# A change to a kernel

A Trainium2 kernel in Tile for eight cores. Each change is traced through the code before it is run; then its result is given, and at the end why.

## The inputs

From the reference program:

~~~python
D_MODEL = 1024
BATCH = 1
SEQ = 128
DEPTH = 2
DEC_BATCH = 1
DEC_SEQ = 1024
PAST_LEN = 128
GRID_W = 64
N_EVEN = (DEPTH + 1) // 2
N_ODD = DEPTH // 2
CONV_CH = D_MODEL // 2
FOURIER_CH = D_MODEL - CONV_CH
FOURIER_GROUPS = 4
FOURIER_GROUP_CH = FOURIER_CH // FOURIER_GROUPS
SSM_GROUP_CH = 16
SSM_GROUPS = D_MODEL // SSM_GROUP_CH
SSM_STATE = 64
D_FF = ((8 * D_MODEL + 3 * 256 - 1) // (3 * 256)) * 256
N_MOD = 6
RMS_EPS = 1e-6
LAMBDA_RE_MAX = -1e-4
kernel_name = 'bidir_conv_fourier_s5_prefix_dit'
_drawn_inputs = setup_float32
def setup_float32(seed: int = 0) -> dict:
    key = jax.random.key(0)
    ks = jax.random.split(key, 24)
    f32 = jnp.float32
    def nrm(k, shape, s):
        return s * jax.random.normal(k, shape, f32)
    G, P, Hg = SSM_GROUPS, SSM_STATE, SSM_GROUP_CH
    lam_shape = (N_ODD, 2, G, P)
    return {
        'x_prompt': nrm(ks[0], (BATCH, SEQ, D_MODEL), 1.0),
        'x_sample': nrm(ks[1], (DEC_BATCH, DEC_SEQ, D_MODEL), 1.0),
        'state_ssm': nrm(ks[2], (DEC_BATCH, N_ODD, 2, G, P, 2), 0.5),
        'c': nrm(ks[3], (DEC_BATCH, D_MODEL), 1.0),
        'c_ctx': nrm(ks[4], (D_MODEL,), 1.0),
        'w_ada': nrm(ks[5], (DEPTH, D_MODEL, N_MOD * D_MODEL), 0.5 * D_MODEL ** -0.5),
        'b_ada': nrm(ks[6], (DEPTH, N_MOD * D_MODEL), 0.02),
        'norm1_g': 1.0 + nrm(ks[7], (DEPTH, D_MODEL), 0.02),
        'norm2_g': 1.0 + nrm(ks[8], (DEPTH, D_MODEL), 0.02),
        'final_g': 1.0 + nrm(ks[9], (D_MODEL,), 0.02),
        'w_in_mix': nrm(ks[10], (N_EVEN, D_MODEL, 3 * CONV_CH + FOURIER_CH), D_MODEL ** -0.5),
        'w_conv': nrm(ks[11], (N_EVEN, 3, CONV_CH), 3 ** -0.5),
        'w_out_mix': nrm(ks[12], (N_EVEN, CONV_CH + FOURIER_CH, D_MODEL), (CONV_CH + FOURIER_CH) ** -0.5),
        'ssm_lambda_re': -0.5 + nrm(ks[13], lam_shape, 0.01),
        'ssm_lambda_im': math.pi * jnp.arange(P, dtype=f32) + nrm(ks[14], lam_shape, 0.01),
        'ssm_log_step': jax.random.uniform(ks[15], (N_ODD, 2, G), f32, math.log(1e-3), math.log(1e-1)),
        'ssm_b_re': nrm(ks[16], (N_ODD, 2, G, P, Hg), (2 * Hg) ** -0.5),
        'ssm_b_im': nrm(ks[17], (N_ODD, 2, G, P, Hg), (2 * Hg) ** -0.5),
        'ssm_c_re': nrm(ks[18], (N_ODD, 2, G, Hg, P), (2 * P) ** -0.5),
        'ssm_c_im': nrm(ks[19], (N_ODD, 2, G, Hg, P), (2 * P) ** -0.5),
        'ssm_d': nrm(ks[20], (N_ODD, D_MODEL), 1.0),
        'w_glu': nrm(ks[21], (N_ODD, D_MODEL, 2 * D_MODEL), D_MODEL ** -0.5),
        'w_ffn_in': nrm(ks[22], (DEPTH, D_MODEL, 2 * D_FF), D_MODEL ** -0.5),
        'w_ffn_out': nrm(ks[23], (DEPTH, D_FF, D_MODEL), D_FF ** -0.5),
    }
def setup_float32(seed=0):
    import zlib
    import numpy as np
    out = dict(_drawn_inputs(seed))
    spreads = {}
    factors = {'norm1_g': 2.916,
     'norm2_g': 7.542,
     'final_g': 8.098,
     'ssm_lambda_re': 20.704,
     'ssm_c_re': 21.6,
     'state_ssm': 8.0,
     'ssm_c_im': 8.0}
    for name, (base, spread) in spreads.items():
        noise = np.random.default_rng([zlib.crc32(name.encode()), seed]).standard_normal(out[name].shape)
        drawn = base * np.exp(spread * noise) if base else spread * noise
        out[name] = __import__('jax').numpy.asarray(drawn.astype(out[name].dtype))
    for name, factor in factors.items():
        out[name] = (out[name] * factor).astype(out[name].dtype)
    return out
def setup_inputs():
    return {k: jnp.asarray(v).astype(jnp.bfloat16) for k, v in setup_float32(0).items()}
~~~

## The kernel

This version passes the check below. Parts that the changes do not touch are left out, as marked.

~~~python
import math
import numpy as np
import ml_dtypes
from concourse import mybir
import concourse.bass as bass
BF = mybir.dt.bfloat16
F32 = mybir.dt.float32
A = mybir.AluOpType
AF = mybir.ActivationFunctionType
GROUPS = [list(range(8))]
ALL = ("core_a", "core_b", "hbm")
T = 16
NI = 73
DFF = 2816
NT = 144
# ... lines 16 to 28 left out
def _consts():
# ... lines 30 to 43 left out
    ang = 2 * np.pi * np.outer(n, n) / 128
    out["cs"] = (np.concatenate([np.cos(ang), np.sin(ang)], 1) / math.sqrt(128)).astype(b16)
    L = 1024
# ... lines 47 to 49 left out
    for hf in range(2):
# ... lines 51 to 70 left out
    mt = np.zeros((2, 32 + NI), np.float32)
# ... lines 72 to 88 left out
    out["cf"] = np.concatenate([np.eye(128), ip[0], ip[1], sg, np.broadcast_to(mt.reshape(1, -1), (128, 2 * (32 + NI)))], 1).astype(np.float32)
    return out
def kernel(tc, ins, outs):
    nc = tc.nc
    V, S, GP, PE, SY = nc.vector, nc.scalar, nc.gpsimd, nc.tensor, nc.sync
    C = {k: nc.inline_tensor(v, name="cst_" + k) for k, v in _consts().items()}
    pid = SY.partition_id()
    par = pid % 2
    from contextlib import ExitStack
    es = ExitStack()
    P = es.enter_context(tc.sbuf_pool(name="main", bufs=1))
    PM = es.enter_context(tc.psum_pool(name="pmm", bufs=4))
    PA = es.enter_context(tc.psum_pool(name="pacc", bufs=2))
    PB = es.enter_context(tc.psum_pool(name="pbg", bufs=2))
    W = es.enter_context(tc.sbuf_pool(name="wts", bufs=1))
    LS = ExitStack()
    L = LS.enter_context(tc.sbuf_pool(name="late", bufs=1))
    TP = ExitStack()
    Q_ = TP.enter_context(tc.sbuf_pool(name="s5tmp", bufs=1))
    ET = mybir.EngineType
    MS = ExitStack()
    MS.enter_context(tc.manual_schedule(engines={ET.SP, ET.PE, ET.DVE, ET.Activation, ET.Pool}))
    NRING = 5
    def ring():
        return W.tile([128, 8, 768], BF, name="rg", tag="rg", bufs=NRING)
    def wl(dst, src, parts=4):
# ... lines 115 to 117 left out
        for k in range(0, n, st):
            e = min(n, k + st)
            SY.dma_start(out=dst[:, k:e, :], in_=v[:, k:e, :])
    scr = nc.dram_tensor("gate_scr", [16, 2], BF)
    gates = [0]
    def gate(ap):
        SY.dma_start(out=scr[gates[0]:gates[0] + 1, 0:ap.shape[1]], in_=ap)
# ... lines 125 to 129 left out
    def bgp():
        return PB.tile([128, 512], F32, name="bg", tag="bg")
    def mat(o, l, r, st, sp):
        PE.matmul(o, lhsT=l, rhs=r, start=st, stop=sp)
    def ld(shape, dt, name, src, eng=None, pool=None, **kw):
        t = (pool or P).tile(shape, dt, name=name)
        (eng or SY).dma_start(out=t[:], in_=src, **kw)
        return t
# ... lines 138 to 140 left out
    SY.dma_start(out=cvec[0:8, :], in_=ins["c_ctx"][:].rearrange("(k p) -> k p", p=128))
    SY.dma_start(out=cvec[8:16, :], in_=c2(ins["c"][:, :]))
    ident = ld([128, 128], BF, "ident", C["ident"][:, :], eng=S)
    wada = ring()
    wl(wada[:, :, 0:256], ins["w_ada"][0, :, bass.ds(pid * 256, 256)], 2)
    E = ExitStack()
    EP = E.enter_context(tc.sbuf_pool(name="early", bufs=1, side="right"))
    xs = ld([128, 1024], BF, "xs", ins["x_sample"][0, :, :], eng=S, pool=EP)
    xp = ld([128, 1024], BF, "xp", ins["x_prompt"][0, :, :], eng=S, pool=EP)
    selt = P.tile([128, 18], BF, name="selt")
    SY.dma_start(out=selt[:], in_=C["sel"][bass.ds(pid, 1), :, :].rearrange("a p f -> p (a f)"))
    rowsB = ld([96, 128], BF, "rowsB", c2(ins["b_ada"][:, :]), eng=GP)
    GP.dma_start(out=rowsA[16:32, :], in_=c2(ins["norm1_g"][:, :]))
# ... lines 154 to 159 stand in the diff
    V.memset(ones[:], 1.0)
    V.memset(rowsA[0:16, :], 0.0)
    epsb = P.tile([128, 1], F32, name="epsb")
# ... lines 163 to 168 stand in the diff
            (0, 2): (wB, 512), (2, 2): (wC, 0), (1, 2): (wC, 256)}
    def load_in(keys):
        for c, m in keys:
            t, o = w_in[(c, m)]
            wl(t[:, :, o:o + 256], wi[:, c * 512 + m * 128:c * 512 + m * 128 + 256], 2)
# ... lines 174 to 176 left out
    cb = ld([128, 128 + 128 + 256 + 112 + 1024], BF, "cb", C["cb"][:, :])
    ij, cs, zwin = cb[:, 0:256], cb[:, 256:512], cb[:, 512:]
    SY.dma_start(out=maskb[:], in_=C["mask"][bass.ds(pid, 1), :].broadcast_to([128, 18]))
    SY.dma_start(out=psg[:], in_=C["psg"][bass.ds(par, 1), :].rearrange("a p -> p a"))
    pt = mm()
    ptb = pt[:].bitcast(BF)
# ... lines 183 to 188 stand in the diff
        ps = mm()
        for b in range(nb):
            for k in range(8):
                mat(ps[:, 2 * b:2 * b + 2], wt[:, k, o + b * 128:o + (b + 1) * 128], sv[:, k, :], k == 0, k == 7)
        return ps
    def gather(dst, src, pat):
        with tc.collective(replica_groups=GROUPS, shared_outs=[dst[:]], sems=1) as cc:
            inc = cc.remote_dma_broadcast_einops(dst[:], src[:], remote_sem=cc.sems[0], repeat=pat)
            cc.wait_inc(cc.sems[0], inc, acquire=[dst[:]])
# ... lines 198 to 203 stand in the diff
    for cs_i in range(2):
        SY.dma_start(out=seqt[:, :, cs_i, :], in_=C["seqt"][:, cs_i, bass.ds(par, 1), :].rearrange("(s p) a m -> p s (a m)", p=128))
# ... lines 206 to 212 stand in the diff
        PE.transpose(ptb[:, 0:68], rowsA[0:68, :], ident[0:68, 0:68])
        vecs = P.tile([128, 68], F32, name="vecs")
        V.tensor_copy(vecs[:], ptb[:, 0:68])
        pt = mm()
        ptb = pt[:].bitcast(BF)
        PE.transpose(ptb[:, 0:96], rowsB[:, :], ident[0:96, 0:96])
# ... lines 219 to 221 left out
    bc2 = lambda a, n: a.unsqueeze(2).broadcast_to([128, n, 2])
    def mk_gs(l, j, g, name):
        t = P.tile([128, 8, 2], F32, name=name)
        b = l * 48 + j * 8
        V.tensor_scalar(t[:], modT[:, b:b + 8, :], 1.0, None, A.add)
# ... lines 227 to 232 left out
    for k0 in range(0, 8, 3):
        n = min(3, 8 - k0)
        ps = mm()
        for j in range(n):
            k = k0 + j
            mat(ps[:, j * 146:j * 146 + 128], xs[:, k * 128:(k + 1) * 128], ident[:], True, True)
            mat(ps[:, j * 146 + 128:(j + 1) * 146], xp[:, k * 128:(k + 1) * 128], selt[:], True, True)
# ... lines 240 to 245 left out
    def square(x, k0, k1, n, eng):
# ... lines 247 to 249 left out
        if eng is S:
# ... lines 251 to 255 left out
    def rstd(n):
        sq = sqs["t"]
        ps = acc()
        for k in range(8):
            mat(ps[:, 0:n], ones[:], sq[:, k, 0:n], k == 0, k == 7)
# ... lines 261 to 266 stand in the diff
    def norm_b(xn, n, gs, sh, h, k):
        V.tensor_scalar(h[:, k, 0:128], xn[:, k, 0:128], gs[:, k, 1:2], sh[:, k, 1:2], A.mult, A.add)
        S.activation(h[:, k, 128:n], xn[:, k, 128:n], AF.Identity, bias=sh[:, k, 0:1], scale=gs[:, k, 0:1])
    def xnt():
        return P.tile([128, 8, 146], BF, name="xn", tag="xn")
    def ht(n, name):
        return P.tile([128, 8, n], BF, name=name, tag="h" if n == NT else "h0")
    def normed(x, n, gs, sh, name):
        rs = rstd(n)
        xn, h = xnt(), ht(n, name)
        for k in range(0, 8, 2):
            norm_a(x, n, rs, xn, k)
# ... lines 279 to 291 left out
    V.tensor_tensor(modT[:, 0:16, :], mr0[:].rearrange("p r (b v) -> p (r b) v", v=2), bc2(bada[:, 0:16], 16), A.add)
# ... lines 293 to 298 left out
    def proj(c, m0, n):
        ps = mm()
        wt, o = w_in[(c, m0)]
        for j in range(n):
            for k in range(8):
                mat(ps[:, j * 146:(j + 1) * 146], wt[:, k, o + j * 128:o + (j + 1) * 128], h[:, k, :], k == 0, k == 7)
        return ps[:, 0:n * 146].rearrange("p (a b) -> p a b", b=146)
    pf = [mm() for _ in range(4)]
    for k in range(8):
        for m in range(4):
            mat(pf[m][:, 0:146], wA[:, k, m * 128:(m + 1) * 128], h[:, k, :], k == 0, k == 7)
# ... lines 310 to 312 left out
    for m0 in (0, 2):
        ps2 = mm()
        ps3 = mm()
        for j in range(2):
            mat(ps2[:, j * 256:(j + 1) * 256], fT[:, m0 + j, 0:128], cs[:], True, True)
            mat(ps3[0:16, j * 256:(j + 1) * 256], fT[:, m0 + j, 128:NT], cs[:], True, True)
# ... lines 319 to 324 left out
    def a2a(pairs, shared):
        with tc.collective(replica_groups=GROUPS, shared_outs=[s[:] for s in shared], sems=1) as cc:
            inc = 0
            for d, s in pairs:
                inc += cc.remote_dma_broadcast_einops(d, s, remote_sem=cc.sems[0], rearrange="R p S f -> S p R f")
# ... lines 330 to 355 stand in the diff
    pS = EP.tile([128, 4, 2, 66], BF, name="pS")
    pP = EP.tile([128, 4, 18], BF, name="pP")
    GP.memset(pS[:], 0.0)
    gp = EP.tile([128, 4, 146], BF, name="gp")
    gq = EP.tile([128, 4, NT], BF, name="gq")
    yc = EP.tile([128, 4, NT], BF, name="yc")
    def conv_half(m0):
# ... lines 363 to 370 left out
        V.tensor_tensor(pP[:, sl, :], pP[:, sl, :], maskb[:].unsqueeze(1).broadcast_to([128, 2, 18]), A.mult)
# ... lines 372 to 374 left out
        for m in range(m0, m0 + 2):
            ysm = yc[:, m, 0:128].rearrange("p (r t) -> p r t", t=64)
            V.tensor_scalar(ysm, pS[:, m, :, 0:64], wcv[:, m:m + 1], None, A.mult)
            V.scalar_tensor_tensor(ysm, pS[:, m, :, 1:65], wcv[:, 4 + m:5 + m], ysm, A.mult, A.add)
            V.scalar_tensor_tensor(ysm, pS[:, m, :, 2:66], wcv[:, 8 + m:9 + m], ysm, A.mult, A.add)
            ysm = yc[:, m, 128:NT]
            V.tensor_scalar(ysm, pP[:, m, 0:16], wcv[:, m:m + 1], None, A.mult)
            V.scalar_tensor_tensor(ysm, pP[:, m, 1:17], wcv[:, 4 + m:5 + m], ysm, A.mult, A.add)
# ... lines 383 to 395 stand in the diff
            mat(psf[:, :], ff[:, s, cs_i * 128:(cs_i + 1) * 128], seqt[:, s, cs_i, :], s == 0 and cs_i == 0, s == 3 and cs_i == 1)
    psp = acc()
    for s in range(8):
        for cs_i in range(2):
            mat(psp[:, 0:64], frp[:, s, cs_i * 128:(cs_i + 1) * 128], prmt[:, s, cs_i, :], s == 0 and cs_i == 0, s == 7 and cs_i == 1)
# ... lines 401 to 406 left out
    wl(wout[:, :, :], ins["w_out_mix"][0, :, 0:768], 8)
    wl(wC[:, :, 512:768], ins["w_out_mix"][0, :, 768:1024], 2)
    yrx = EP.tile([128, 8, 72], BF, name="yrx")
    with tc.collective(replica_groups=GROUPS, shared_outs=[mr1[:], yrx[:]], sems=2) as cc:
        i1 = cc.remote_dma_broadcast_einops(mr1[:], ms1[:], remote_sem=cc.sems[0], repeat="R p f -> S p R f")
        i2 = cc.remote_dma_broadcast_einops(yrx[:], ysend[:], remote_sem=cc.sems[1], rearrange="R p S f -> S p R f")
# ... lines 413 to 418 stand in the diff
        V.tensor_copy(yf[:, q, 0:128].rearrange("p (m h) -> p h m", h=2), yv[:, q, :, 0:64])
    V.tensor_copy(yf[:, :, 128:NT].rearrange("p q (m h) -> p q h m", h=2), yv[:, :, :, 64:72])
    def put_mod(src, nb, b0):
        V.tensor_tensor(modT[:, b0:b0 + 8 * nb, :].rearrange("p (r b) v -> p r b v", b=nb),
                        src[:].rearrange("p r (b v) -> p r b v", v=2),
# ... lines 424 to 429 stand in the diff
    x1 = P.tile([128, 8, NT], F32, name="x1", tag="x", bufs=2)
    for k0 in range(0, 8, 3):
        n = min(3, 8 - k0)
        ps = acc()
        for j in range(n):
            for k in range(8):
                src = yc[:, k, :] if k < 4 else yf[:, k - 4, :]
                mat(ps[:, j * NT:(j + 1) * NT], (wout if k0 + j < 6 else wC)[:, k, ((k0 + j) * 128 if k0 + j < 6 else (k0 + j - 2) * 128):((k0 + j) * 128 if k0 + j < 6 else (k0 + j - 2) * 128) + 128], src, k == 0, k == 7)
# ... lines 438 to 440 left out
    E.close()
    def ffn_weights(l, extra=None):
        g, u = [], []
        for c in range(8):
            n = 384 if c < 7 else 128
            t = ring()
            wl(t[:, :, 0:n], ins["w_ffn_in"][l, :, c * 384:c * 384 + n], 4 if c < 7 else 1)
            wl(t[:, :, 384:384 + n], ins["w_ffn_in"][l, :, DFF + c * 384:DFF + c * 384 + n], 4 if c < 7 else 1)
            g.append(t)
        wo = []
        for q in range(4):
            t = ring()[:].rearrange("p a b -> p (a b)")[:, 0:22 * 256].rearrange("p (k c) -> p k c", c=256)
            wl(t, ins["w_ffn_out"][l, :, q * 256:(q + 1) * 256], 7)
# ... lines 454 to 457 left out
    def swiglu(h, wts, xo, g2, hook=None):
        gi, wo = wts
        mid = P.tile([128, 22, NT], BF, name="mid", tag="mid")
        for c in range(8):
            n = 3 if c < 7 else 1
            pg, pu = mm(), mm()
            for k in range(8 if c == 0 else 0):
                for pp, o in ((pg, 0), (pu, 384)):
                    mat(pp[:, 0:NT], gi[c][:, k, o:o + 128], h[:, k, :], k == 0, k == 7)
            for pp, o in ((pg, 0), (pu, 384)):
                for j in range(1 if c == 0 else 0, n):
                    for k in range(8):
                        mat(pp[:, j * NT:(j + 1) * NT], gi[c][:, k, o + j * 128:o + (j + 1) * 128], h[:, k, :], k == 0, k == 7)
            sg = P.tile([128, 432], BF, name="sg", tag="sg", bufs=2)
# ... lines 472 to 475 left out
        xn = P.tile([128, 8, NT], F32, name="xn_", tag="x", bufs=2)
        for k0 in range(0, 8, 2):
            n = 2
            ps = acc()
            for j in range(n):
                for k in range(22):
                    mat(ps[:, j * NT:(j + 1) * NT], wo[k0 // 2][:, k, j * 128:(j + 1) * 128], mid[:, k, :], k == 0, k == 21)
# ... lines 483 to 489 left out
    def load_a2():
        wa2[0] = ring()
        wl(wa2[0][:], ins["w_ada"][1, :, bass.ds(pid * 768, 768)], 8)
    gsx = {}
    def ada1():
# ... lines 495 to 498 left out
        gather(mr2, ms2, "R p f -> S p R f")
        put_mod(mr2, 6, 48)
        gsx[1] = mk_gs(1, 1, n1g[1], "gs11")
        gsx[2] = mk_gs(1, 4, n2g[1], "gs21")
    X5 = {}
    def prep_gen():
# ... lines 505 to 582 stand in the diff
        pbb = pb[:].bitcast(BF)
        for d in range(2):
            PE.transpose(pbb[:, d * 128:(d + 1) * 128], ct[:, d, 0:2, :].rearrange("q c p -> q (c p)"), ident[:])
            PE.transpose(pbb[:, 256 + d * 128:256 + (d + 1) * 128], ct[:, d, 1:3, :].rearrange("q c p -> q (c p)"), ident[:])
        V.tensor_scalar(bX[:].rearrange("p g d h -> p d g h"), pbb[:, 0:256].rearrange("p (d g h) -> p d g h", d=2, g=8), sgn[:], None, A.mult)
        V.tensor_scalar(bY[:].rearrange("p g d h -> p d g h"), pbb[:, 256:512].rearrange("p (d g h) -> p d g h", d=2, g=8), -1.0, None, A.mult)
        cX = QR.tile([128, 8, 2, 16], BF, name="cX")
        V.tensor_copy(cX[:], bX[:])
        bin_ = QR.tile([128, 8, 2, 16], BF, name="bin")
        V.tensor_copy(bin_[64:128], bir[64:128])
        V.tensor_scalar(bin_[0:64], bir[0:64], -1.0, None, A.mult)
        B1 = QR.tile([128, 8, 2, 16], F32, name="B1")
        B2 = QR.tile([128, 8, 2, 16], F32, name="B2")
        tb = QR.tile([128, 8, 2, 16], F32, name="tb")
        kr = par4[:, 2, :, :].unsqueeze(3).broadcast_to([128, 8, 2, 16])
        ki = par4[:, 3, :, :].unsqueeze(3).broadcast_to([128, 8, 2, 16])
        V.tensor_tensor(B1[:], bri[:], kr, A.mult)
        V.tensor_tensor(tb[:], bin_[:], ki, A.mult)
        V.tensor_tensor(B1[:], B1[:], tb[:], A.add)
# ... lines 602 to 637 stand in the diff
        win = L2.tile([128, 8, 2, 2, 256], BF, name="win_s5")
        Mt = L2.tile([128, 8, 3, 128], BF, name="Mt")
        TB = ExitStack()
        QB = TB.enter_context(tc.sbuf_pool(name="s5q", bufs=1))
        Qms = []
        for g0 in range(0, 8, 4):
            Qm = QB.tile([128, 4, 2, 31, 16], BF, name="Qm", tag="Qm", bufs=2)
            GP.memset(Qm[:, :, 0, 16:31, :], 0.0)
            GP.memset(Qm[:, :, 1, 0:15, :], 0.0)
            for d in range(2):
                for gh in range(2):
                    ga = g0 + 2 * gh
                    gsl = slice(ga, ga + 2)
                    sh4 = [128, 2, 16, 16]
                    def pw(t, o):
                        return t[:, gsl, d, o:o + 16].unsqueeze(3).broadcast_to(sh4)
                    def cfb(t):
                        return t[:, gsl, d, :].unsqueeze(2).broadcast_to(sh4)
                    def lin(out, a, b, sub, eng):
                        t1 = QB.tile(sh4, F32, name="t1", tag="t1" + str(eng is V))
                        t2 = QB.tile(sh4, F32, name="t2", tag="t2" + str(eng is V))
                        eng.tensor_tensor(t1[:], a[0], a[1], A.mult)
                        eng.tensor_tensor(t2[:], b[0], b[1], A.mult)
                        eng.tensor_tensor(out, t1[:], t2[:], A.subtract if sub else A.add)
                    lin(Qm[:, 2 * gh:2 * gh + 2, d, 15 * d:15 * d + 16, :], (pw(PR, 0), cfb(B1)), (pw(PI, 0), cfb(B2)), False, V)
                    lin(WA[:, gsl, d, :, :], (pw(PR, 16), cfb(bX)), (pw(PI, 16), cfb(bY)), False, GP)
                    yield
# ... lines 665 to 667 left out
            for g in range(g0, g0 + 4):
                for d in range(2):
                    pb = bgp()
                    for a in range(2):
                        mat(pb[:, a * 256:(a + 1) * 256], qs(g, d, 15 * d + 8 * a), ij[:], True, True)
                    (V.tensor_copy if d else S.copy)(win[:, g, d, :, :], pb[:, 0:512].rearrange("p (a c) -> p a c", a=2))
                if g % 2:
                    yield
            for g in range(g0, g0 + 4):
                pb = bgp()
                mat(pb[:, 0:512], ij[:, 128:256], WA[:, g, :, :, :].rearrange("p d t h -> p (d t h)"), True, True)
# ... lines 679 to 684 stand in the diff
            def qs(g, d, s0, Qm=Qm, g0=g0):
                return Qm[:, g - g0, d, s0:s0 + 8, :].rearrange("p s h -> p (s h)")
            for g in range(g0, g0 + 4):
                pb = bgp()
                for j in range(8):
                    for d in range(2):
                        mat(pb[:, j * 16:(j + 1) * 16], qs(g, d, 15 - j), cX[:, g, d, :], d == 0, d == 1)
                for j in range(8):
                    mat(pb[:, 128 + j * 16:128 + (j + 1) * 16], qs(g, 0, 7 - j), cX[:, g, 0, :], True, True)
                for j in range(8):
                    mat(pb[:, 256 + j * 16:256 + (j + 1) * 16], qs(g, 1, 23 - j), cX[:, g, 1, :], True, True)
                V.scalar_tensor_tensor(Mt[:, g, 0, :], ident[:], dvec[:, g:g + 1], pb[:, 0:128], A.mult, A.add)
# ... lines 697 to 702 stand in the diff
        X5.update(par4=par4, h0t=h0t, sn=sn, cn=cn, coef=coef, hb=hb, WA=WA, WB=WB, win=win, Mt=Mt)
    prep = prep_gen()
    def s5step(n=1):
        for _ in range(n):
            if X5.get("stop"):
                return
            if next(prep, None) == "mt":
# ... lines 710 to 717 left out
    MS.close()
    MS.enter_context(tc.manual_schedule(engines={ET.SP}))
# ... lines 720 to 724 left out
    h0t, sn, cn, coef, hb, WA, WB, win, Mt = (X5[k] for k in ("h0t", "sn", "cn", "coef", "hb", "WA", "WB", "win", "Mt"))
    K = LS.enter_context(tc.sbuf_pool(name="s5run", bufs=1))
# ... lines 727 to 729 left out
    for k0 in range(0, 8, 3):
        n = min(3, 8 - k0)
        t = ring()
        for i, o in enumerate((0, 1024)):
            wl(t[:, :, i * n * 128:(i + 1) * n * 128], ins["w_glu"][0, :, o + k0 * 128:o + (k0 + n) * 128], 4)
# ... lines 735 to 745 left out
    for g0 in range(0, 8, 2):
        ps = mm()
        for g in range(g0, g0 + 2):
            for a in range(2):
                o = (g - g0) * 144 + a * 72
                for t in range(8):
                    mat(ps[:, o:o + 72], win_lhs(g, t), uv[:, 8 * a + t, :], t == 0, t == 7)
        (V.tensor_copy if g0 % 4 else S.copy)(U[:, g0:g0 + 2, :, :], ps[:, 0:288].rearrange("p (g a q) -> p g a q", g=2, a=2))
    Z = K.tile([128, 8, 2, NI], F32, name="Z")
    V.memset(Z[:, :, 0, 0:1], 0.0)
    V.tensor_copy(Z[:, :, 1, 0:1], h0t[:, :, 1:2])
    Zs = K.tile([128, 8, 2, NI], F32, name="Zs")
    zc = K.tile([128, 8, 2, 72], BF, name="zc")
    zs = K.tile([128, 8, 2, 72], BF, name="zs")
    Yb = K.tile([128, 8, 2, 72], BF, name="Yb")
    for g0 in range(0, 8, 2):
        gsl = slice(g0, g0 + 2)
        pS_, pJ_ = mm(), mm()
        for pp, o in ((pS_, 0), (pJ_, 128)):
            for g in range(g0, g0 + 2):
                for d in range(2):
                    c0 = ((g - g0) * 2 + d) * 72
                    for a in range(2):
                        rhs = U[:, g, a, :] if d == 0 else U[:, g, a, ::-1]
                        mat(pp[:, c0:c0 + 72], win[:, g, d, a, o:o + 128], rhs, a == 0, a == 1)
        v4 = lambda t: t[:, 0:288].rearrange("p (g d q) -> p g d q", g=2, d=2)
        t1 = K.tile([128, 2, 2, 72], F32, name="zt1", tag="zt1", bufs=2)
        t2 = K.tile([128, 2, 2, 72], F32, name="zt2", tag="zt2", bufs=2)
        V.tensor_tensor(t1[:], v4(pS_), cn[:, gsl, :, 33:105], A.mult)
        V.tensor_tensor(t2[:], v4(pJ_), sn[:, gsl, :, 33:105], A.mult)
        GP.tensor_tensor(Z[:, gsl, :, 1:73], t1[:], t2[:], A.add)
        GP.tensor_tensor(Z[:, gsl, 0, 9:10], Z[:, gsl, 0, 9:10], hb[:, gsl].unsqueeze(2), A.add)
        fl = lambda t: t[:, gsl, :, :].rearrange("p g d m -> p (g d m)")
        V.tensor_tensor_scan(fl(Zs), fl(coef), fl(Z), 0.0, A.mult, A.add)
        V.tensor_tensor(zc[:, gsl, :, :], Zs[:, gsl, :, 0:72], cn[:, gsl, :, 32:104], A.mult)
        GP.tensor_tensor(zs[:, gsl, :, :], Zs[:, gsl, :, 0:72], sn[:, gsl, :, 32:104], A.mult)
        V.tensor_copy(zc[:, gsl, 0, 8:9], h0t[:, gsl, 0:1])
        V.memset(zc[:, gsl, 1, 64:65], 0.0)
        GP.memset(zs[:, gsl, 0, 8:9], 0.0)
        GP.memset(zs[:, gsl, 1, 64:65], 0.0)
        ps = acc()
        for g in range(g0, g0 + 2):
            for b in range(2):
                o = ((g - g0) * 2 + b) * 72
                seq = [(Mt[:, g, 0 if b == 0 else 1, :], U[:, g, 0, :]), (Mt[:, g, 2 if b == 0 else 0, :], U[:, g, 1, :])]
                for d in range(2):
                    rv = slice(None) if d == 0 else slice(None, None, -1)
                    for wt, zz in ((WA, zc), (WB, zs)):
                        seq.append((wt[:, g, d, 8 * b:8 * b + 8, :].rearrange("p t h -> p (t h)"), zz[:, g, d, rv]))
                for i, (l_, r_) in enumerate(seq):
                    mat(ps[:, o:o + 72], l_, r_, i == 0, i == len(seq) - 1)
        S.copy(Yb[:, gsl, :, :], ps[:, 0:288].rearrange("p (g b q) -> p g b q", g=2, b=2))
    zt = K.tile([128, 1152], BF, name="zt")
    zv = zt[:].rearrange("p (q t) -> p t q", t=16)
    for t0, n in ((0, 6), (6, 5), (11, 5)):
        ps = mm()
        for j in range(n):
            t = t0 + j
            for g in range(8):
                mat(ps[:, j * 72:(j + 1) * 72], win_lhs(t % 8, g), Yb[:, g, t // 8, :], g == 0, g == 7)
        S.activation(zv[:, t0:t0 + n, :], ps[:, 0:n * 72].rearrange("p (t q) -> p t q", q=72), AF.Gelu_apprx_tanh)
    zr = K.tile([128, 8, NT], BF, name="zr")
    a2a([(zr[:, :, 0:128], zt[:, 128:1152].rearrange("p (r f) -> p r f", r=8)),
         (zr[:, :, 128:NT], zt[:, 0:128].rearrange("p (r f) -> p r f", r=8))], [zr])
    fz = K.tile([128, 2, 2, 8], F32, name="fz")
    for d, ix in ((0, 8), (1, 72)):
        V.tensor_tensor(fz[:, 0, d, :], Zs[:, :, d, ix], cn[:, :, d, 32 + ix], A.mult)
        V.tensor_tensor(fz[:, 1, d, :], Zs[:, :, d, ix], sn[:, :, d, 32 + ix], A.mult)
    pb = bgp()
    for i in range(2):
        mat(pb[0:16, 0:128], fz[:, i, :, :].rearrange("p d g -> p (d g)"), ijf[:, i, :], i == 0, i == 1)
    stt = P.tile([16, 128], BF, name="stt")
    V.tensor_copy(stt[:], pb[0:16, 0:128])
    x3 = P.tile([128, 8, NT], F32, name="x3", tag="x", bufs=2)
    for k0 in range(0, 8, 3):
        n = min(3, 8 - k0)
        pa, pg = mm(), mm()
        for pp, o in ((pg, 1), (pa, 0)):
            for j in range(n):
                for k in range(8):
                    mat(pp[:, j * NT:(j + 1) * NT], wglu[k0 // 3][:, k, (o * n + j) * 128:(o * n + j + 1) * 128], zr[:, k, :], k == 0, k == 7)
        th = K.tile([128, 432], F32, name="th", tag="th", bufs=2)
        S.activation(th[:, 0:n * NT], pg[:, 0:n * NT], AF.Tanh, scale=0.5)
        V.tensor_scalar(th[:, 0:n * NT], th[:, 0:n * NT], 0.5, 0.5, A.mult, A.add)
# ... lines 830 to 833 left out
    LS.close()
    K = es.enter_context(tc.sbuf_pool(name="fin", bufs=1))
    h = normed(x3, NT, gs21, mod(1, 3), "h4")
    x4 = swiglu(h, wf1, x3, mod(1, 5))
    rs = rstd(NT)
    yT = K.tile([128, 8, NT], BF, name="yT")
    for k in range(8):
        V.scalar_tensor_tensor(yT[:, k, :], x4[:, k, :], fg[:, k:k + 1], rs[:, 0:NT], A.mult, A.mult)
    p1, p2 = mm(), mm()
    b1, b2 = p1[:].bitcast(BF), p2[:].bitcast(BF)
    for k in range(8):
        PE.transpose(b1[:, k * 128:(k + 1) * 128], yT[:, k, 0:128], ident[:])
        PE.transpose(b2[0:16, k * 128:(k + 1) * 128], yT[:, k, 128:NT], ident[:])
# ... lines 847 to 854 left out
    with tc.collective(replica_groups=GROUPS, shared_outs=[fin[:], fip[:], fst[:]], sems=1) as cc:
        inc = 0
        for d, s in ((fst, stt), (fip, yp), (fin, yo)):
            inc += cc.remote_dma_broadcast_einops(d[:], s[:], remote_sem=cc.sems[0], repeat="R p f -> S p R f")
        cc.wait_inc(cc.sems[0], inc, acquire=[fin[:], fip[:], fst[:]])
    SY.dma_start(out=outs[1][0, :, :].rearrange("(r p) f -> p r f", p=128), in_=fin[:])
    SY.dma_start(out=outs[0][0, :, :].rearrange("(r p) f -> p r f", p=16), in_=fip[:])
    for d in range(2):
        SY.dma_start(out=outs[2][0, 0, d, :, :, :].rearrange("(r g) p c -> g r (p c)", g=8), in_=fst[8 * d:8 * d + 8, :, :])
    MS.close()
    es.close()
~~~

## The check

Each version is built for the chip and then run in the instruction-level simulator with its race detector on. The run must end, and the outputs must be finite and agree with the reference within bounds. A version can fail by a data race, a semaphore race, a deadlock, NaN or inf, wrong values, a read of memory that it has not written, or a refusal by the build. The simulator fills memory that was never written with NaN and refuses most reads of bytes that still belong to an earlier tile. Tile gives a tile its slot at its first write; tiles of one tag take their slots in the order in which the code first writes them, while other ready work may be reordered; a deadlock over slots is found when the kernel is built.

## Change 1, to the kernel above

~~~diff
--- before.py
+++ after.py
@@ -154,6 +154,15 @@
     GP.dma_start(out=rowsA[32:48, :], in_=c2(ins["norm2_g"][:, :]))
     GP.dma_start(out=rowsA[48:56, :], in_=ins["final_g"][:].rearrange("(k p) -> k p", p=128))
     GP.dma_start(out=rowsA[56:68, :], in_=c2(ins["w_conv"][0, :, :]))
+    lam = Q_.tile([16, 2, 64], BF, name="lam")
+    lst = Q_.tile([16, 1], BF, name="lst")
+    h016 = Q_.tile([16, 128], BF, name="h016")
+    d8 = Q_.tile([8, 16], BF, name="d8")
+    GP.dma_start(out=lst[:], in_=ins["ssm_log_step"][0, :, :].rearrange("d (g o) -> (d g) o", o=1))
+    GP.dma_start(out=lam[:, 0, :], in_=ins["ssm_lambda_re"][0, :, :, :].rearrange("d g p -> (d g) p"))
+    GP.dma_start(out=lam[:, 1, :], in_=ins["ssm_lambda_im"][0, :, :, :].rearrange("d g p -> (d g) p"))
+    GP.dma_start(out=h016[:], in_=ins["state_ssm"][0, 0, :, :, :, :].rearrange("d g p c -> (d g) (p c)"))
+    GP.dma_start(out=d8[:], in_=ins["ssm_d"][:, :].rearrange("o (g h) -> (o g) h", h=16))
     maskb = EP.tile([128, 18], BF, name="maskb")
     psg = EP.tile([128, 1], F32, name="psg")
     ones = P.tile([128, 128], BF, name="ones")
@@ -163,6 +172,8 @@
     V.memset(epsb[:], 1e-6)
     warm = P.tile([128, 1], F32, name="warm")
     S.activation(warm[:], epsb[:], AF.Silu)
+    hp = Q_.tile([128, 1], F32, name="hp")
+    V.memset(hp[:], math.pi / 2)
     wi = ins["w_in_mix"][0, :, :]
     wA, wB, wC = ring(), ring(), ring()
     w_in = {(3, 0): (wA, 0), (3, 2): (wA, 256), (0, 0): (wA, 512), (2, 0): (wB, 0), (1, 0): (wB, 256),
@@ -183,6 +194,38 @@
     PE.transpose(ptb[:, 0:16], cvec[0:16, :], ident[0:16, 0:16])
     sc_ = P.tile([128, 16], BF, name="silc")
     S.activation(sc_[:], ptb[:, 0:16], AF.Silu)
+    step = Q_.tile([16, 1], F32, name="step")
+    sm = Q_.tile([16, 4, 128], F32, name="sm")
+    lr = Q_.tile([16, 2, 64], F32, name="lr")
+    li = Q_.tile([16, 2, 64], F32, name="li")
+    s16 = Q_.tile([16, 4, 128], F32, name="s16")
+    a16 = Q_.tile([16, 2, 128], F32, name="a16")
+    t16 = Q_.tile([16, 2, 128], F32, name="t16")
+    nr, ni, dn = s16[:, 1, :], s16[:, 0, :], s16[:, 3, :]
+    lrf, lif = lr[:].rearrange("p a b -> p (a b)"), li[:].rearrange("p a b -> p (a b)")
+    MAGIC = 12582912.0
+    TWO_PI = 2 * math.pi
+    HI = float(np.float32(6.28125))
+    LO = float(np.float32(TWO_PI - 6.28125))
+    S.activation(step[:], lst[:], AF.Exp)
+    V.tensor_scalar(lr[:], lam[:, 0:1, :].broadcast_to([16, 2, 64]), -1e-4, None, A.min)
+    V.tensor_copy(li[:], lam[:, 1:2, :].broadcast_to([16, 2, 64]))
+    def reduce_angle(ang, tmp, eng):
+        eng.tensor_scalar(tmp, ang, 1.0 / TWO_PI, MAGIC, A.mult, A.add)
+        eng.tensor_scalar(tmp, tmp, MAGIC, None, A.subtract)
+        if eng is V:
+            V.scalar_tensor_tensor(ang, tmp, -HI, ang, A.mult, A.add)
+            V.scalar_tensor_tensor(ang, tmp, -LO, ang, A.mult, A.add)
+        else:
+            tm2 = sm[:, 2, :]
+            for c in (HI, LO):
+                eng.tensor_scalar(tm2, tmp, -c, None, A.mult)
+                eng.tensor_tensor(ang, tm2, ang, A.add)
+        eng.tensor_scalar(ang, ang, 3.1415925, -3.1415925, A.min, A.max)
+    def sincos(sin, cos, ang, tmp, np_):
+        S.activation(sin, ang, AF.Sin)
+        S.activation(tmp, ang, AF.Abs)
+        S.activation(cos, tmp, AF.Sin, bias=hp[0:np_, :], scale=-1.0)
     modT = P.tile([128, 96, 2], F32, name="modT")
     sv = sc_[:].rearrange("p (v k) -> p k v", k=8)
     def ada(wt, o, nb):
@@ -198,6 +241,9 @@
     ps = ada(wada, 0, 2)
     ms0 = P.tile([128, 4], F32, name="ms0")
     V.tensor_copy(ms0[:], ps[:, 0:4])
+    V.tensor_scalar(sm[:, 1, :], lif, step[:, 0:1], None, A.mult)
+    V.tensor_scalar(sm[:, 0, :], lrf, step[:, 0:1], None, A.mult)
+    S.activation(s16[:, 2, :], sm[:, 0, :], AF.Exp)
     mr0 = P.tile([128, 8, 4], F32, name="mr0")
     gate(ms0[0:1, 0:1].bitcast(BF))
     load_in([(0, 0), (2, 0), (1, 0)])
@@ -206,7 +252,30 @@
     for cs_i in range(2):
         SY.dma_start(out=prmt[:, :, cs_i, :], in_=C["prmt"][:, cs_i, bass.ds(par, 1), :].rearrange("(s p) a m -> p s (a m)", p=16))
     wl(wada[:, :, 256:768], ins["w_ada"][0, :, bass.ds(pid * 512 + 2048, 512)], 4)
-    gather(mr0, ms0, "R p f -> S p R f")
+    cf = L.tile([128, 128 + 256 + 1 + 2 * (32 + NI)], F32, name="cf")
+    identf, ijf, sgn = cf[:, 0:128], cf[:, 128:384].rearrange("p (i c) -> p i c", i=2), cf[:, 384:385]
+    mt = cf[:, 385:].rearrange("p (d m) -> p d m", d=2)
+    bri = Q_.tile([128, 8, 2, 16], BF, name="bri")
+    bir = Q_.tile([128, 8, 2, 16], BF, name="bir")
+    ct = Q_.tile([128, 2, 3, 64], BF, name="ct")
+    h016s = Q_.tile([16, 2, 64], BF, name="h016s")
+    d88 = Q_.tile([8, 8, 16], BF, name="d88")
+    with tc.collective(replica_groups=GROUPS, shared_outs=[mr0[:]], sems=1) as cc:
+        inc = cc.remote_dma_broadcast_einops(mr0[:], ms0[:], remote_sem=cc.sems[0], repeat="R p f -> S p R f")
+        GP.dma_start(out=cf[:], in_=C["cf"][:, :])
+        for i, nm in ((0, "ssm_c_re"), (1, "ssm_c_im"), (2, "ssm_c_re")):
+            GP.dma_start(out=ct[:, :, i, :], in_=ins[nm][0, :, :, :, :].rearrange("d g h p -> (g h) d p"))
+        cc.wait_inc(cc.sems[0], inc, acquire=[mr0[:]])
+    for (t, hf, nm) in ((bri, 0, "ssm_b_re"), (bri, 1, "ssm_b_im"), (bir, 0, "ssm_b_im"), (bir, 1, "ssm_b_re")):
+        for d in range(2):
+            GP.dma_start(out=t[64 * hf:64 * hf + 64, :, d, :], in_=ins[nm][0, d, :, :, :].rearrange("g p h -> p g h"))
+    GP.tensor_copy(a16[:, 0, :], sm[:, 1, :])
+    reduce_angle(a16[:, 0, :], a16[:, 1, :], GP)
+    GP.tensor_tensor(dn, lrf, lrf, A.mult)
+    GP.tensor_tensor(t16[:, 0, :], lif, lif, A.mult)
+    GP.tensor_tensor(dn, dn, t16[:, 0, :], A.add)
+    GP.tensor_copy(h016s[:], h016[:].rearrange("q (p c) -> q c p", c=2))
+    GP.tensor_copy(d88[:], d8[:].unsqueeze(1).broadcast_to([8, 8, 16]))
     def rowvecs():
         pt = mm()
         ptb = pt[:].bitcast(BF)
@@ -261,6 +330,8 @@
         rs = P.tile([128, 146], F32, name="rs", tag="rs")
         S.activation(rs[:, 0:n], ps[:, 0:n], AF.Sqrt, bias=epsb[:], scale=1.0 / 1024)
         V.reciprocal(rs[:, 0:n], rs[:, 0:n])
+        wp = bgp()
+        mat(wp[0:1, 0:128], epsb[:], rs[:, 0:128], True, True)
         return rs
     def norm_a(x, n, rs, xn, k):
         V.tensor_tensor(xn[:, k:k + 2, 0:n], x[:, k:k + 2, 0:n], rs[:, 0:n].unsqueeze(1).broadcast_to([128, 2, n]), A.mult)
@@ -330,26 +401,6 @@
             cc.wait_inc(cc.sems[0], inc, acquire=[s[:] for s in shared])
     gate(fsend[0:1, 7, 0:2])
     load_in([(0, 2), (2, 2), (1, 2)])
-    cf = ld([128, 128 + 256 + 1 + 2 * (32 + NI)], F32, "cf", C["cf"][:, :], pool=L)
-    identf, ijf, sgn = cf[:, 0:128], cf[:, 128:384].rearrange("p (i c) -> p i c", i=2), cf[:, 384:385]
-    mt = cf[:, 385:].rearrange("p (d m) -> p d m", d=2)
-    lam = Q_.tile([16, 2, 2, 64], BF, name="lam")
-    lst = Q_.tile([16, 1], BF, name="lst")
-    h016 = Q_.tile([16, 128], BF, name="h016")
-    SY.dma_start(out=lam[:, 0, 0, :], in_=ins["ssm_lambda_re"][0, :, :, :].rearrange("d g p -> (d g) p"))
-    SY.dma_start(out=lam[:, 1, 0, :], in_=ins["ssm_lambda_im"][0, :, :, :].rearrange("d g p -> (d g) p"))
-    SY.dma_start(out=lst[:], in_=ins["ssm_log_step"][0, :, :].rearrange("d (g o) -> (d g) o", o=1))
-    SY.dma_start(out=h016[:], in_=ins["state_ssm"][0, 0, :, :, :, :].rearrange("d g p c -> (d g) (p c)"))
-    bri = Q_.tile([128, 8, 2, 16], BF, name="bri")
-    bir = Q_.tile([128, 8, 2, 16], BF, name="bir")
-    for (t, hf, nm) in ((bri, 0, "ssm_b_re"), (bri, 1, "ssm_b_im"), (bir, 0, "ssm_b_im"), (bir, 1, "ssm_b_re")):
-        for d in range(2):
-            SY.dma_start(out=t[64 * hf:64 * hf + 64, :, d, :], in_=ins[nm][0, d, :, :, :].rearrange("g p h -> p g h"))
-    ct = Q_.tile([128, 2, 3, 64], BF, name="ct")
-    for i, nm in ((0, "ssm_c_re"), (1, "ssm_c_im"), (2, "ssm_c_re")):
-        SY.dma_start(out=ct[:, :, i, :], in_=ins[nm][0, :, :, :, :].rearrange("d g h p -> (g h) d p"))
-    d8 = Q_.tile([8, 16], BF, name="d8")
-    SY.dma_start(out=d8[:], in_=ins["ssm_d"][:, :].rearrange("o (g h) -> (o g) h", h=16))
     frx = EP.tile([128, 8, 256], BF, name="frx")
     frp = EP.tile([16, 8, 256], BF, name="frp")
     a2a([(frx[:], fsend[:]), (frp[:], fsp[:])], [frx, frp])
@@ -383,13 +434,23 @@
             V.scalar_tensor_tensor(ysm, pP[:, m, 2:18], wcv[:, 8 + m:9 + m], ysm, A.mult, A.add)
         V.tensor_tensor(yc[:, sl, :], yc[:, sl, :], gq[:, sl, :], A.mult)
     conv_half(0)
+    sincos(s16[:, 0, :], s16[:, 1, :], a16[:, 0, :], a16[:, 1, :], 16)
     ps = ada(wada, 256, 4)
     ms1 = P.tile([128, 8], F32, name="ms1")
     V.tensor_copy(ms1[:], ps[:, 0:8])
+    wpb = bgp()
+    mat(wpb[:, 0:128], ident[:], yc[:, 0, 0:128], True, True)
     mr1 = P.tile([128, 8, 8], F32, name="mr1")
     ff = EP.tile([128, 4, 256], BF, name="ff")
     for s in (0, 2):
         V.scalar_tensor_tensor(ff[:, s:s + 2, :], frx[:, s + 4:s + 6, :], psg[:, 0:1], frx[:, s:s + 2, :], A.mult, A.add)
+    V.reciprocal(dn, dn)
+    V.tensor_tensor(nr, nr, s16[:, 2, :], A.mult)
+    V.tensor_scalar(nr, nr, -1.0, None, A.add)
+    V.tensor_tensor(ni, ni, s16[:, 2, :], A.mult)
+    V.tensor_tensor(t16[:, 0, :], nr, lrf, A.mult)
+    V.tensor_tensor(t16[:, 1, :], ni, lif, A.mult)
+    V.tensor_tensor(sm[:, 2, :], t16[:, 0, :], t16[:, 1, :], A.add)
     psf = acc()
     for s in range(4):
         for cs_i in range(2):
@@ -413,6 +474,16 @@
         cc.wait_inc(cc.sems[0], i1, acquire=[mr1[:]])
         cc.wait_inc(cc.sems[1], i2, acquire=[yrx[:]])
     conv_half(2)
+    V.tensor_tensor(t16[:, 0, :], ni, lrf, A.mult)
+    V.tensor_tensor(t16[:, 1, :], nr, lif, A.mult)
+    V.tensor_tensor(sm[:, 3, :], t16[:, 0, :], t16[:, 1, :], A.subtract)
+    for i in (2, 3):
+        V.tensor_tensor(sm[:, i, :], sm[:, i, :], dn, A.mult)
+    pb = bgp()
+    for i in range(4):
+        PE.transpose(pb[:, i * 16:(i + 1) * 16], sm[:, i, :], identf[0:16, 0:16])
+    par4 = L.tile([128, 4, 8, 2], F32, name="par4")
+    par4p = pb[:, 0:64].rearrange("p (i d g) -> p i g d", i=4, d=2)
     yf = EP.tile([128, 4, NT], BF, name="yf")
     yv = yrx[:].rearrange("p (q h) f -> p q h f", h=2)
     for q in range(4):
@@ -424,6 +495,24 @@
                         bada[:, b0:b0 + 8 * nb].rearrange("p (r b) -> p r b", b=nb).unsqueeze(3).broadcast_to([128, 8, nb, 2]), A.add)
     put_mod(mr1, 4, 16)
     gs20 = mk_gs(0, 4, n2g[0], "gs20")
+    V.tensor_copy(par4[:], par4p)
+    sn = L.tile([128, 8, 2, 32 + NI], F32, name="sn")
+    cn = L.tile([128, 8, 2, 32 + NI], F32, name="cn")
+    sP = Q_.tile([128, 8, 2, 32], F32, name="sP")
+    cP = Q_.tile([128, 8, 2, 32], F32, name="cP")
+    angP = Q_.tile([128, 8, 2, 32], F32, name="angP")
+    tmpP = Q_.tile([128, 8, 2, 32], F32, name="tmpP")
+    mag = Q_.tile([128, 8, 2, 32], F32, name="mag")
+    r16 = Q_.tile([128, 8, 2], F32, name="r16")
+    fP = lambda t: t[:].rearrange("p g d m -> p (g d m)")
+    mtP = mt[:, :, 0:32].unsqueeze(1).broadcast_to([128, 8, 2, 32])
+    b32 = lambda i: par4[:, i, :, :].unsqueeze(3).broadcast_to([128, 8, 2, 32])
+    V.tensor_tensor(mag[:], mtP, b32(0), A.mult)
+    S.activation(mag[:], mag[:], AF.Exp)
+    S.activation(r16[:], par4[:, 0, :, :], AF.Exp, scale=16.0)
+    V.tensor_tensor(angP[:], mtP, b32(1), A.mult)
+    reduce_angle(fP(angP), fP(tmpP), V)
+    sincos(fP(sP), fP(cP), fP(angP), fP(tmpP), 128)
     def resid(xn, xo, k, pa, g, off):
         V.scalar_tensor_tensor(xn[:, k, 0:128], pa[:, 0:128], g[:, k, 1:2], xo[:, k, 0:128], A.mult, A.add)
         V.scalar_tensor_tensor(xn[:, k, 128:NT], pa[:, 128:NT], g[:, k, 0:1], xo[:, k, 128 + off:NT + off], A.mult, A.add)
@@ -505,78 +594,20 @@
         L2 = LS.enter_context(tc.sbuf_pool(name="late2", bufs=1, side="right"))
         TR = ExitStack()
         QR = TR.enter_context(tc.sbuf_pool(name="s5tmp2", bufs=1, side="right"))
-        lam2 = QR.tile([16, 2, 2, 64], BF, name="lam2")
-        V.tensor_copy(lam2[:], lam[:, :, 0:1, :].broadcast_to([16, 2, 2, 64]))
-        step = QR.tile([16, 1], F32, name="step")
-        V.tensor_copy(step[:], lst[:])
-        S.activation(step[:], step[:], AF.Exp)
-        sm = QR.tile([16, 4, 128], F32, name="sm")
-        lr = QR.tile([16, 128], F32, name="lr")
-        li = QR.tile([16, 128], F32, name="li")
-        V.tensor_scalar(lr[:], lam2[:, 0, :, :].rearrange("p a b -> p (a b)"), -1e-4, None, A.min)
-        V.tensor_copy(li[:], lam2[:, 1, :, :].rearrange("p a b -> p (a b)"))
-        V.tensor_scalar(sm[:, 0, :], lr[:], step[:, 0:1], None, A.mult)
-        V.tensor_scalar(sm[:, 1, :], li[:], step[:, 0:1], None, A.mult)
-        MAGIC = 12582912.0
-        TWO_PI = 2 * math.pi
-        HI = float(np.float32(6.28125))
-        LO = float(np.float32(TWO_PI - 6.28125))
-        hpi = {}
-        hp = QR.tile([128, 1], F32, name="hp")
-        V.memset(hp[:], math.pi / 2)
-        def sincos(sin, cos, ang, tmp, np_):
-            V.tensor_scalar(tmp, ang, 1.0 / TWO_PI, MAGIC, A.mult, A.add)
-            V.tensor_scalar(tmp, tmp, MAGIC, None, A.subtract)
-            V.scalar_tensor_tensor(ang, tmp, -HI, ang, A.mult, A.add)
-            V.scalar_tensor_tensor(ang, tmp, -LO, ang, A.mult, A.add)
-            V.tensor_scalar(ang, ang, 3.1415925, -3.1415925, A.min, A.max)
-            S.activation(sin, ang, AF.Sin)
-            S.activation(tmp, ang, AF.Abs)
-            S.activation(cos, tmp, AF.Sin, bias=hp[0:np_, :], scale=-1.0)
-        s16 = QR.tile([16, 4, 128], F32, name="s16")
-        a16 = QR.tile([16, 2, 128], F32, name="a16")
-        V.tensor_copy(a16[:, 0, :], sm[:, 1, :])
-        sincos(s16[:, 0, :], s16[:, 1, :], a16[:, 0, :], a16[:, 1, :], 16)
-        S.activation(s16[:, 2, :], sm[:, 0, :], AF.Exp)
-        yield
-        nr, ni, dn = s16[:, 1, :], s16[:, 0, :], s16[:, 3, :]
-        V.tensor_tensor(nr, nr, s16[:, 2, :], A.mult)
-        V.tensor_scalar(nr, nr, -1.0, None, A.add)
-        V.tensor_tensor(ni, ni, s16[:, 2, :], A.mult)
-        t16 = QR.tile([16, 2, 128], F32, name="t16")
-        V.tensor_tensor(dn, lr[:], lr[:], A.mult)
-        V.tensor_tensor(t16[:, 0, :], li[:], li[:], A.mult)
-        V.tensor_tensor(dn, dn, t16[:, 0, :], A.add)
-        V.reciprocal(dn, dn)
-        V.tensor_tensor(t16[:, 0, :], nr, lr[:], A.mult)
-        V.tensor_tensor(t16[:, 1, :], ni, li[:], A.mult)
-        V.tensor_tensor(sm[:, 2, :], t16[:, 0, :], t16[:, 1, :], A.add)
-        V.tensor_tensor(t16[:, 0, :], ni, lr[:], A.mult)
-        V.tensor_tensor(t16[:, 1, :], nr, li[:], A.mult)
-        V.tensor_tensor(sm[:, 3, :], t16[:, 0, :], t16[:, 1, :], A.subtract)
-        for i in (2, 3):
-            V.tensor_tensor(sm[:, i, :], sm[:, i, :], dn, A.mult)
-        yield
-        pb = bgp()
-        for i in range(4):
-            PE.transpose(pb[:, i * 16:(i + 1) * 16], sm[:, i, :], identf[0:16, 0:16])
-        par4 = L.tile([128, 4, 8, 2], F32, name="par4")
-        V.tensor_copy(par4[:], pb[:, 0:64].rearrange("p (i d g) -> p i g d", i=4, d=2))
+        PR = QR.tile([128, 8, 2, 32], F32, name="PR")
+        PI = QR.tile([128, 8, 2, 32], F32, name="PI")
+        V.tensor_tensor(PR[:], mag[:], cP[:], A.mult)
+        V.tensor_tensor(PI[:], mag[:], sP[:], A.mult)
         pb = bgp()
         pbb = pb[:].bitcast(BF)
-        h016s = QR.tile([16, 2, 64], BF, name="h016s")
-        V.tensor_copy(h016s[:], h016[:].rearrange("q (p c) -> q c p", c=2))
         PE.transpose(pbb[:, 0:16], h016s[:].rearrange("q c p -> q (c p)"), ident[0:16, 0:16])
         h0t = L.tile([128, 8, 2], F32, name="h0t")
         V.tensor_copy(h0t[:], pbb[:, 0:16].rearrange("p (d g) -> p g d", d=2))
-        d88 = QR.tile([8, 8, 16], BF, name="d88")
-        V.tensor_copy(d88[:], d8[:].unsqueeze(1).broadcast_to([8, 8, 16]))
         pb = bgp()
         pbb = pb[:].bitcast(BF)
         PE.transpose(pbb[:, 0:8], d88[:].rearrange("g t h -> g (t h)"), ident[0:8, 0:8])
         dvec = QR.tile([128, 8], F32, name="dvec")
         V.tensor_copy(dvec[:], pbb[:, 0:8])
-        yield
         bX = QR.tile([128, 8, 2, 16], F32, name="bX")
         bY = QR.tile([128, 8, 2, 16], F32, name="bY")
         pb = bgp()
@@ -602,36 +633,6 @@
         V.tensor_tensor(B2[:], bin_[:], kr, A.mult)
         V.tensor_tensor(tb[:], bri[:], ki, A.mult)
         V.tensor_tensor(B2[:], B2[:], tb[:], A.subtract)
-        yield
-        NM = 32 + NI
-        TA = ExitStack()
-        QA = TA.enter_context(tc.sbuf_pool(name="s5ang", bufs=1))
-        ang = QA.tile([128, 8, 2, NM], F32, name="ang")
-        tmp = QA.tile([128, 8, 2, NM], F32, name="tmpa")
-        sn = L.tile([128, 8, 2, NM], F32, name="sn")
-        cn = L.tile([128, 8, 2, NM], F32, name="cn")
-        mtb = mt[:].unsqueeze(1).broadcast_to([128, 8, 2, NM])
-        V.tensor_tensor(ang[:], mtb, par4[:, 1, :, :].unsqueeze(3).broadcast_to([128, 8, 2, NM]), A.mult)
-        f2 = lambda t: t[:].rearrange("p g d m -> p (g d m)")
-        sincos(f2(sn), f2(cn), f2(ang), f2(tmp), 128)
-        yield
-        TA.close()
-        mag = QR.tile([128, 8, 2, 32], F32, name="mag")
-        V.tensor_tensor(mag[:], mt[:, :, 0:32].unsqueeze(1).broadcast_to([128, 8, 2, 32]), par4[:, 0, :, :].unsqueeze(3).broadcast_to([128, 8, 2, 32]), A.mult)
-        S.activation(mag[:], mag[:], AF.Exp)
-        r16 = QR.tile([128, 8, 2], F32, name="r16")
-        S.activation(r16[:], par4[:, 0, :, :], AF.Exp, scale=16.0)
-        PR = QR.tile([128, 8, 2, 32], F32, name="PR")
-        PI = QR.tile([128, 8, 2, 32], F32, name="PI")
-        V.tensor_tensor(PR[:], mag[:], cn[:, :, :, 0:32], A.mult)
-        V.tensor_tensor(PI[:], mag[:], sn[:, :, :, 0:32], A.mult)
-        coef = L.tile([128, 8, 2, NI], F32, name="coef")
-        V.tensor_copy(coef[:], r16[:].unsqueeze(3).broadcast_to([128, 8, 2, NI]))
-        V.memset(coef[:, :, :, 0:1], 0.0)
-        V.memset(coef[:, :, 0, 9:10], 0.0)
-        V.memset(coef[:, :, 1, 65:66], 0.0)
-        hb = L.tile([128, 8], F32, name="hb")
-        V.tensor_tensor(hb[:], r16[:, :, 0], h0t[:, :, 0], A.mult)
         yield
         WA = L2.tile([128, 8, 2, 16, 16], BF, name="WA")
         WB = L2.tile([128, 8, 2, 16, 16], BF, name="WB")
@@ -679,6 +680,24 @@
                 S.copy(WB[:, g, :, :, :].rearrange("p d t h -> p (d t h)"), pb[:, 0:512])
                 if g % 2:
                     yield
+        TA = ExitStack()
+        QA = TA.enter_context(tc.sbuf_pool(name="s5ang", bufs=1))
+        ang = QA.tile([128, 16, NI], F32, name="ang")
+        tmp = QA.tile([128, 16, NI], F32, name="tmpa")
+        V.tensor_tensor(ang[:].rearrange("p (g d) m -> p g d m", d=2), mt[:, :, 32:].unsqueeze(1).broadcast_to([128, 8, 2, NI]), par4[:, 1, :, :].unsqueeze(3).broadcast_to([128, 8, 2, NI]), A.mult)
+        f3 = lambda t: t[:].rearrange("p g m -> p (g m)")
+        reduce_angle(f3(ang), f3(tmp), V)
+        yield
+        nsl = lambda t: t[:, :, :, 32:].rearrange("p g d m -> p (g d) m")
+        sincos(nsl(sn), nsl(cn), ang[:], tmp[:], 128)
+        coef = L.tile([128, 8, 2, NI], F32, name="coef")
+        V.tensor_copy(coef[:], r16[:].unsqueeze(3).broadcast_to([128, 8, 2, NI]))
+        V.memset(coef[:, :, :, 0:1], 0.0)
+        V.memset(coef[:, :, 0, 9:10], 0.0)
+        V.memset(coef[:, :, 1, 65:66], 0.0)
+        hb = L.tile([128, 8], F32, name="hb")
+        V.tensor_tensor(hb[:], r16[:, :, 0], h0t[:, :, 0], A.mult)
+        yield
         yield "mt"
         for g0 in range(0, 8, 4):
             Qm = Qms[g0 // 4]
@@ -697,6 +716,7 @@
                 S.copy(Mt[:, g, 1:3, :], pb[:, 128:384].rearrange("p (a c) -> p a c", a=2))
                 if g % 2:
                     yield
+        TA.close()
         TB.close()
         TR.close()
         TP.close()
~~~

### Trace

1. Hunks in order:
 - @154: five GP loads into Q_ tiles (lam, lst, h016, d8).
 - @163: hp in Q_.
 - @183: step, sm, lr, li, s16, a16, t16 in Q_; reduce_angle is split from sincos.
 - @198: products with step, and an Exp.
 - @206: cf in L; bri, bir, ct, h016s, d88 in Q_; the mr0 collective is inlined with four GP loads inside it; GP arithmetic follows.
 - @261: an unread matmul into tag "bg".
 - @330: the old SY loads go.
 - @383, @413, @424: the 16-row algebra, par4, sn/cn, and sP, cP, angP, tmpP, mag, r16 in Q_.
 - @505: the prep head shrinks.
 - @602: the 105-wide angle block and its pool go.
 - @679: pool s5ang now opens inside s5q.
 - @697: TA.close() moves to the end.

2. Are lam, lst, h016 and d8 written under those names before being read? The GP loads write them at @154. `S.activation(step[:], lst[:], AF.Exp)` and the lr/li lines come later, and Tile tracks the tile dependence. lam is now [16,2,64]; `lam[:, 0:1, :].broadcast_to([16, 2, 64])` repeats the real part twice, giving 128 columns as lam2 did. The values match.

3. Does GP's angle reduction agree with V's? The first trip has c = HI: tm2 = -6.28125·k, then ang += tm2; the second has c = LO. The order is the same as the two scalar_tensor_tensor lines. tm2 is sm[:, 2, :], rewritten later by V after sincos has consumed a16. All operands are in SBUF, so the rule that GpSimd cannot reach PSUM is respected. Each GP op keeps the partitions of its input, so no Q7 core reads another core's share. Closed.

4. Are the s16 rows consistent? ni = row 0 takes the sine, nr = row 1 the cosine, row 2 the Exp, and dn = row 3 GP's lr²+li². V then takes `V.reciprocal(dn, dn)` and forms sm rows 2 and 3 with the old formulas. t16[:, 0, :] is read by GP before V reuses it, which is a tracked dependence.

5. Is any part of sn/cn read unwritten? Columns 0..31 are never written now. Readers use 33:105, 32:104 and 32+ix (40, 104), all within 32..104, which `nsl` writes: 16·73 elements, with g stride 210 and d stride 105, so (g d) merges. PR and PI take cP and sP instead. mt[:, :, 0:32] and mt[:, :, 32:] both come from cf, which stays in L. No gap.

6. Do the removed blocks take ordering with them? The old SY loads and the V copies were ordered by tile dependence, and so are their replacements. The four loads inside the collective write cf and ct, while its wait is on cc.sems[0] for mr0. Their first readers, the transposes of sm and of ct, come later under those names. How the collective treats extra DMAs is not printed.

7. Can the unread matmuls block tag "bg" (2 slots)? wp and wpb are written by PE and have no reader, so their release depends on PE alone. The par4 tile is held from the transposes until `V.tensor_copy(par4[:], par4p)`, with no printed bgp() in between, and no prep tile crosses a yield. wp is [1,128] fp32, with a K=128, M=1 fp32 pair: legal, and within one bank. wpb reads only yc[:, 0, 0:128], which conv_half(0) wrote. No cycle is seen.

8. Pool nesting: s5q then s5ang open on the left, and TA, TB, TR, TP close in that order, so LIFO holds. However, s5ang and s5q now coexist, whereas `TA.close()` formerly came before s5q opened. Does the space suffice?

9. Bytes per partition at the open of s5ang:
 - W: 5·12288 = 61440.
 - L: cf 2380 + sn, cn 13440 + coef 4672 + par4 256 + h0t 64 + hb 32 = 20844.
 - Q_: lam 256, lst/d8/hp/step about 128, h016 256, sm 2048, lr+li 1024, s16 2048, a16+t16 2048, bri+bir 512, ct 768, h016s+d88 512, five 2048-byte tiles 10240, r16 64 = 19904.
 - L2: WA+WB 16384, win 16384, Mt 6144 = 38912.
 - QR: PR+PI 4096, dvec 32, bX+bY 2048, cX+bin 1024, B1+B2+tb 3072 = 10272.
 - QB: Qm 2·7936 = 15872, four temporaries of 2048 = 8192, together 24064.
 - QA: 2·16·73·4 = 9344.
 These total 184780.

10. P, from printed tiles: x 2·4608 = 9216, mid 6336, sg 1728, xn 2336, h 2304, h0 2336, rs 584, modT 768, mr0 128, mr1 256, ones, ident and rowsB 768, selt 36, vecs 272, stt 256, three gs tiles 192, small ones about 88. The sum is 27604, so the total is 212384.

11. The Trainium skill's SBUF page gives 224 KiB active less 16 KiB of descriptor scratch, about 208 KiB = 212992, so 608 bytes remain. Names whose declarations are left out but which the printed code uses still need room: the square tile `sqs["t"]`, read as sq[:, k, 0:n] over eight k up to the final rstd, at least 8·144·2 = 2304 if BF beside ones and in a slot of its own; mr2, which put_mod(mr2, 6, 48) reads as 8·12 values, 384 in F32; bada, 96 columns, at least 192; and rowsA, 256. That is about 3136, some 2.5 KB past the limit.

12. Is that growth really new? The old peak at s5q had Q_ 2112, QR 20640, QB 24064 and no QA. The change is Q_ +17792, QR −10368, QA +9344 = +16768. The old total was about 198.8 kB and fitted. Moving sP, cP, mag and the 16-row tiles into Q_ alone would still fit; with QA on top of QB the sum passes the limit. The unseen tiles' pools and tags and the builder's exact limit leave doubt: a square tile sharing a tag would bring the sum back to the edge.

13. Weighing: names, indices, values, PSUM slots and ordering close. The riskiest dataflow access, columns 0..31 of sn/cn, is closed by the readers' 32-and-up slices. What remains is the SBUF sum, met at build before any run. The likeliest failure is a refusal for lack of space when s5ang opens over s5q, held with moderate confidence because about 3 kB of it is inferred from left-out declarations.

Verdict before the run: the build refuses it (chance of passing: 46 in 100).

### Result

The version was refused by the build.

~~~text
ValueError: Not enough space for pool "s5q" with 23.5 kb per partition, max_allocated=0 in MemoryType.SB. There was 23.25 kb per partition left
Pool allocated at kernel.py:726
~~~

## Why change 1 failed

Another version passed the same check. Against the failing version (the hunks that bear on the fault; 2 others are left out):

~~~diff
--- before.py
+++ after.py
@@ -496,8 +496,8 @@
     put_mod(mr1, 4, 16)
     gs20 = mk_gs(0, 4, n2g[0], "gs20")
     V.tensor_copy(par4[:], par4p)
-    sn = L.tile([128, 8, 2, 32 + NI], F32, name="sn")
-    cn = L.tile([128, 8, 2, 32 + NI], F32, name="cn")
+    sn = L.tile([128, 8, 2, NI], F32, name="sn")
+    cn = L.tile([128, 8, 2, NI], F32, name="cn")
     sP = Q_.tile([128, 8, 2, 32], F32, name="sP")
     cP = Q_.tile([128, 8, 2, 32], F32, name="cP")
     angP = Q_.tile([128, 8, 2, 32], F32, name="angP")
@@ -594,8 +594,7 @@
         L2 = LS.enter_context(tc.sbuf_pool(name="late2", bufs=1, side="right"))
         TR = ExitStack()
         QR = TR.enter_context(tc.sbuf_pool(name="s5tmp2", bufs=1, side="right"))
-        PR = QR.tile([128, 8, 2, 32], F32, name="PR")
-        PI = QR.tile([128, 8, 2, 32], F32, name="PI")
+        PR, PI = angP, tmpP
         V.tensor_tensor(PR[:], mag[:], cP[:], A.mult)
         V.tensor_tensor(PI[:], mag[:], sP[:], A.mult)
         pb = bgp()
@@ -680,16 +679,12 @@
                 S.copy(WB[:, g, :, :, :].rearrange("p d t h -> p (d t h)"), pb[:, 0:512])
                 if g % 2:
                     yield
-        TA = ExitStack()
-        QA = TA.enter_context(tc.sbuf_pool(name="s5ang", bufs=1))
-        ang = QA.tile([128, 16, NI], F32, name="ang")
-        tmp = QA.tile([128, 16, NI], F32, name="tmpa")
-        V.tensor_tensor(ang[:].rearrange("p (g d) m -> p g d m", d=2), mt[:, :, 32:].unsqueeze(1).broadcast_to([128, 8, 2, NI]), par4[:, 1, :, :].unsqueeze(3).broadcast_to([128, 8, 2, NI]), A.mult)
-        f3 = lambda t: t[:].rearrange("p g m -> p (g m)")
-        reduce_angle(f3(ang), f3(tmp), V)
+        V.tensor_tensor(sn[:], mt[:, :, 32:].unsqueeze(1).broadcast_to([128, 8, 2, NI]), par4[:, 1, :, :].unsqueeze(3).broadcast_to([128, 8, 2, NI]), A.mult)
+        reduce_angle(fP(sn), fP(cn), V)
         yield
-        nsl = lambda t: t[:, :, :, 32:].rearrange("p g d m -> p (g d) m")
-        sincos(nsl(sn), nsl(cn), ang[:], tmp[:], 128)
+        S.activation(fP(cn), fP(sn), AF.Abs)
+        S.activation(fP(cn), fP(cn), AF.Sin, bias=hp[:], scale=-1.0)
+        S.activation(fP(sn), fP(sn), AF.Sin)
         coef = L.tile([128, 8, 2, NI], F32, name="coef")
         V.tensor_copy(coef[:], r16[:].unsqueeze(3).broadcast_to([128, 8, 2, NI]))
         V.memset(coef[:, :, :, 0:1], 0.0)
@@ -716,7 +711,6 @@
                 S.copy(Mt[:, g, 1:3, :], pb[:, 128:384].rearrange("p (a c) -> p a c", a=2))
                 if g % 2:
                     yield
-        TA.close()
         TB.close()
         TR.close()
         TP.close()
~~~

The rule comes from the message: opening a pool needs its whole size free, and "s5q" asked for 23.5 kb with 23.25 kb left.

The request recounts exactly. `Qm` is 7936 bytes with `bufs=2`, so 15872; the four temporaries made by `lin` add 8192; the total is 24064 bytes. The shortage is 256 bytes.

The change puts `sm`, `lr`, `li`, `s16`, `a16`, `t16`, `sP`, `cP`, `angP`, `tmpP` and `mag` into `Q_`, which stays open beneath "s5q". Printed `Q_` tiles grow by about 17.8 kB, while `QR` gives up about 10.4 kB. The net growth of roughly 7.4 kB used up the room the passing kernel had there. "s5ang" opens inside "s5q", so its 9344 bytes are likely not part of this shortage.

The repair cures it. `sn` and `cn` without the 32 unused columns free 4096 bytes, and `PR, PI = angP, tmpP` frees 4096 more. About 7936 bytes would then remain above "s5q", too few for "s5ang"; angles reduced in place in `sn` and `cn` remove that pool and its `TA.close()`.

On a chip. The build refuses this version, so no program exists and nothing reaches a chip.

The trace in hindsight. Steps 9 to 12 decided it, but they put the overflow one pool late.

- Step 9, "bri+bir 512": each is 8·2·16·2 = 512, so 1024; `Q_` is 20416 and the sum 185292.
- Step 10, "212384": 212896; it also leaves out the printed tile `cb`, which `ld` puts in `P` (1648 BF columns, 3296 bytes), so 216192.
- Step 12, "Q_ 2112": about 2.6 kB; "about 198.8 kB": about 202.6 kB with the bytes missed in steps 9 and 10.
- Step 12, "alone would still fit": likely false, since "s5q" lacks 256 bytes before "s5ang" opens.
- Step 13, "when s5ang opens over s5q": the message names "s5q".

Step 11 guessed at left-out tiles, about 3.1 kB. With a 208 KiB limit the message implies about 9.7 kB that step 10 did not count: 3296 bytes of `cb` and about 6.4 kB unprinted. The doubt about space is settled; that about DMAs inside the collective likely is too, since no printed hunk of the version that passed touches those loads. No second fault was named.

To carry over. When tiles move from a short-lived pool into one that stays open beneath later pools, add up the bytes at each later pool's opening, in opening order. Count each pool before any pool nested inside it.
